# A change to a kernel

A Trainium2 kernel in raw Bass. Each change is traced through the code before it is run; then its result is given, and at the end why.

## The inputs

From the reference program:

~~~python
D_MODEL = 1024
BATCH = 1
SEQ = 256
DEPTH = 2
CHUNK = 64
N_A_LAYERS = DEPTH // 2
N_B_LAYERS = DEPTH - N_A_LAYERS
HEAD_DIM = 64
SB_HEADS = D_MODEL // HEAD_DIM
SB_BLOCK = 128
SW_Q_HEADS = D_MODEL // HEAD_DIM
SW_KV_HEADS = max(1, SW_Q_HEADS // 8)
SW_WINDOW = 128
SW_WINDOW_CHUNKS = SW_WINDOW // CHUNK
ROPE_THETA = 10000.0
N_GROUPS = 4
EXPERTS_PER_GROUP = 8
TOP_K_IN_GROUP = 2
EXPERT_FF = D_MODEL // 2
RMS_EPS = 1e-6
NEG_INF = -1e30
kernel_name = "yoco_stickbreak_swa_sink_hmoe"
_drawn_inputs = setup_inputs
def setup_inputs(seed: int = 0) -> dict:
    key = jax.random.key(seed)
    ks = jax.random.split(key, 20)
    f32 = jnp.float32
    D, NA, NB, L = D_MODEL, N_A_LAYERS, N_B_LAYERS, DEPTH
    G, Eg, F = N_GROUPS, EXPERTS_PER_GROUP, EXPERT_FF
    def nrm(k, shape, scale):
        return jax.random.normal(k, shape, f32) * scale
    def gain(k, shape):
        return 1.0 + 0.02 * jax.random.normal(k, shape, f32)
    sb_w = SB_HEADS * HEAD_DIM
    q_w = SW_Q_HEADS * HEAD_DIM
    kv_w = 2 * SW_KV_HEADS * HEAD_DIM
    return {
        "x": jax.random.normal(ks[0], (BATCH, SEQ, D), f32),
        "a_norm": gain(ks[1], (NA, D)),
        "a_w_qkv": nrm(ks[2], (NA, D, 3 * sb_w), D ** -0.5),
        "a_w_o": nrm(ks[3], (NA, sb_w, D), sb_w ** -0.5),
        "kv_norm": gain(ks[4], (D,)),
        "kv_w": nrm(ks[5], (D, kv_w), D ** -0.5),
        "b_norm": gain(ks[6], (NB, D)),
        "b_w_q": nrm(ks[7], (NB, D, q_w), D ** -0.5),
        "b_sinks": nrm(ks[8], (NB, SW_Q_HEADS), 0.5),
        "b_w_o": nrm(ks[9], (NB, q_w, D), q_w ** -0.5),
        "ffn_norm": gain(ks[10], (L, D)),
        "moe_w_group": nrm(ks[11], (L, D, G), D ** -0.5),
        "moe_b_group": nrm(ks[12], (L, G), 0.01),
        "moe_w_router": nrm(ks[13], (L, D, G, Eg), D ** -0.5),
        "moe_b_router": nrm(ks[14], (L, G, Eg), 0.01),
        "moe_w_gate": nrm(ks[15], (L, G, Eg, D, F), D ** -0.5),
        "moe_w_up": nrm(ks[16], (L, G, Eg, D, F), D ** -0.5),
        "moe_w_down": nrm(ks[17], (L, G, Eg, F, D), F ** -0.5),
        "final_norm": gain(ks[18], (D,)),
    }
def setup_inputs(seed=0):
    import zlib
    import numpy as np
    out = dict(_drawn_inputs(seed))
    spreads = {}
    factors = {'kv_norm': 3.284,
     'b_norm': 7.267,
     'b_sinks': 8.0,
     'moe_b_router': 3.561,
     'final_norm': 2.909}
    for name, (base, spread) in spreads.items():
        noise = np.random.default_rng([zlib.crc32(name.encode()), seed]).standard_normal(out[name].shape)
        drawn = base * np.exp(spread * noise) if base else spread * noise
        out[name] = __import__('jax').numpy.asarray(drawn.astype(out[name].dtype))
    for name, factor in factors.items():
        out[name] = (out[name] * factor).astype(out[name].dtype)
    return out
~~~

## The kernel

This version passes the check below. Parts that the changes do not touch are left out, as marked.

~~~python
from contextlib import ExitStack
import numpy as np
import concourse.bass as bass
from concourse import mybir
F32 = mybir.dt.float32
BF16 = mybir.dt.bfloat16
I32 = mybir.dt.int32
U32 = mybir.dt.uint32
ALU = mybir.AluOpType
ACT = mybir.ActivationFunctionType
AX = mybir.AxisListType
P = 128
SEQ, D = 256, 1024
T = SEQ // P
KD = D // P
DH = 64
HEADS = D // DH
PAIRS = HEADS // 2
KVH = 2
CHUNK = 64
NCH = SEQ // CHUNK
NG, NE = 4, 8
EXP = NG * NE
NPAD = 8
NLOG = NPAD + EXP
FF = D // 2
CAP = 32
QUAD = P // CAP
RING = 12
SLOT = 4096
SLOTS_GROUP = 3 * NE
N_A, N_B = 8, 5
WARM_START = 6
WARM_LAST = (3, 3, 3)
EPS = 1e-6
FAR = 10000.0
SCALE = DH ** -0.5
N_THR = SEQ // CAP - 1
N_GAIN = 5
A_ID = 0
A_GAIN = A_ID + P
A_REST = A_GAIN + N_GAIN * KD
A_IOTA = A_REST
A_THR = A_IOTA + CAP
A_ROUTER = A_THR + 8
A_BIAS = A_ROUTER + 2 * KD * NLOG
N_FIXED = A_BIAS + 2 * NLOG
A_TRI = N_FIXED
N_TRI = 4 * P
A_ROPE = A_TRI + N_TRI
C_COS, C_SIN, C_SINK = 0, T * DH, 2 * T * DH
N_ROPE = C_SINK + PAIRS
N_SMALL = A_ROPE + N_ROPE
SCR_A, SCR_B = 8, 4
A_AT = (0, 1, 2, 3, 4, 5, 6, 7)
B_AT = (10, 0, 1, 2, 3)
MOE_AT = (2 * (10, 11, 0, 1, 2, 3, 4, 5, 8, 9, 6, 7), 2 * (8, 9, 6, 7, 10, 11, 0, 1, 4, 5, 2, 3))
FREE_LAP = (9, 10, 11, 12, 13, 13, 14, 15, 16, 16, 17, 18)
def bc(ap, axis, n):
    shape = list(ap.shape)
    assert shape[axis] == 1
    shape[axis] = n
    return ap.broadcast_to(shape)
def in_slots(w, cols):
    w = np.asarray(w)[..., cols]
    k = w.shape[-2] // P
    return np.moveaxis(w.reshape(w.shape[:-2] + (k, P, w.shape[-1])), -3, -2)
def attention_slots(qkv, o):
    slots = [in_slots(qkv, slice(2 * D + 512 * i, 2 * D + 512 * (i + 1))) for i in range(2)]
    for i in range(4):
        cols = np.r_[256 * i:256 * (i + 1), D + 256 * i:D + 256 * (i + 1)]
        slots.append(in_slots(qkv, cols))
    slots += [in_slots(o, slice(512 * i, 512 * (i + 1))) for i in range(2)]
    return np.stack([a.reshape(P, SLOT) for a in slots])
def window_slots(kv, q, o):
    first = np.zeros((P, SLOT), np.float32)
    first[:, 0:KD * 256] = in_slots(kv, slice(0, 256)).reshape(P, -1)
    slots = [first]
    for w in (q, o):
        slots += [in_slots(w, slice(512 * i, 512 * (i + 1))).reshape(P, SLOT) for i in range(2)]
    return np.stack(slots)
def expert_slots(gate, up, down):
    both = np.stack([in_slots(gate, slice(None)), in_slots(up, slice(None))], 3)
    both = both.reshape(NG, NE, P, 2, 2, KD // 2, FF).transpose(0, 1, 4, 2, 3, 5, 6)
    last = in_slots(down, slice(None)).reshape(NG, NE, 1, P, SLOT)
    both = both.reshape(NG, NE, 2, P, SLOT)
    return np.concatenate([both, last], 2).reshape(NG * SLOTS_GROUP, P, SLOT)
# ... lines 88 to 109 left out
    half = DH // 2
# ... lines 111 to 118 left out
def build(nc, x, small_in, w_a, w_moe0, w_b, w_moe1, final_norm, out):
    w_moe = (w_moe0, w_moe1)
    ctx = ExitStack()
    with ctx:
        def sb(name, shape, dt=F32):
            return ctx.enter_context(nc.sbuf_tensor(name, shape, dt))
        def sem(name):
            return ctx.enter_context(nc.semaphore(name))
# ... lines 127 to 138 left out
        ss = sb("ss", [P, 3, T])
        npass = sb("npass", [P, 2], I32)
        cnt = sb("cnt", [P, 2])
        expo = sb("expo", [P, 1])
        ps = ctx.enter_context(nc.psum_tensor("ps", [P, 8, 512], F32))
        ident = par[:, A_ID:A_ID + P]
# ... lines 145 to 149 left out
        xg = xT
        def cutter(flat, size):
            at = [0]
            def cut(n):
                at[0] += n
                assert at[0] <= size
                return flat[:, at[0] - n:at[0]]
            return cut
        cut = cutter(ring[:, SCR_A:SCR_A + 2, :].rearrange("p b n -> p (b n)"), 2 * SLOT)
        v_rows = cut(T * D).rearrange("p (t n) -> p t n", t=T)
# ... lines 160 to 167 left out
        cut = cutter(ring[:, SCR_B:SCR_B + 2, :].rearrange("p b n -> p (b n)"), 2 * SLOT)
        q_rows = cut(T * D).rearrange("p (t n) -> p t n", t=T)
# ... lines 170 to 178 left out
            "p (t h a d) -> p t h a d", t=T, h=KVH, a=2)
        ropes = oT[:, 2:6, :].rearrange("p t n -> p (t n)").rearrange("p (b n) -> p b n", b=2)
        pT = xT[:, :, :].rearrange("p k n -> p (k n)").rearrange(
            "p (b m n) -> p b m n", b=2, m=PAIRS)
        flat_o = oT[:, :, :].rearrange("p k n -> p (k n)")
        cut = cutter(flat_o, KD * SEQ)
        yq = cut(D)
        selg = cut(T * NE * CAP).rearrange("p (t n) -> p t n", t=T)
        selT = cut(2 * T * P).rearrange("p (q t n) -> p q t n", q=2, t=T)
        tiny = cutter(flat_o, D)
        logit = tiny(T * NLOG).rearrange("p (t n) -> p t n", t=T)
        gtop8 = tiny(T * 8).rearrange("p (t n) -> p t n", t=T)
        etop8 = tiny(T * 8).rearrange("p (t n) -> p t n", t=T)
        esel = tiny(T * 8).rearrange("p (t n) -> p t n", t=T)
        goh = tiny(T * NG).rearrange("p (t n) -> p t n", t=T)
        gexp = tiny(T * NG).rearrange("p (t n) -> p t n", t=T)
        gsum = tiny(T)
        oh = tiny(2 * T * NE).rearrange("p (r t n) -> p r t n", r=2, t=T)
        prod = tiny(T * EXP).rearrange("p (t g e) -> p t g e", t=T, g=NG)
        e2 = tiny(T)
        w12 = tiny(2 * T).rearrange("p (r t) -> p r t", r=2)
        wsum = tiny(T * NE).rearrange("p (t n) -> p t n", t=T)
        msum = tiny(T * NE).rearrange("p (t n) -> p t n", t=T)
        thr = tiny(8)
        fgain = ring[:, MOE_AT[1][12], 0:D]
        flat_x = xT[:, :, :].rearrange("p k n -> p (k n)").rearrange("p (t n) -> p t n", t=T)
        acc = ps[:, 0:4, :].rearrange("p (t h) n -> p t h n", t=T)
        B_GU, B_Y, B_HT, B_SEL = 4, 5, 6, 7
        B_XG = (B_SEL, B_Y)
        first_in = sem("first_in")
        landed = [sem(f"landed{i}") for i in range(RING)]
        freed = sem("freed")
        x_in = [sem(f"x_in{t}") for t in range(T)]
# ... lines 212 to 218 left out
        squared = sem("squared")
# ... lines 220 to 270 left out
        selt_psum = sem("selt_psum")
        selt_done = sem("selt_done")
# ... lines 273 to 276 left out
        silu_done = sem("silu_done")
        hact_done = sem("hact_done")
        ht_psum = sem("ht_psum")
        ht_done = sem("ht_done")
        y_psum = sem("y_psum")
        y_act = sem("y_act")
        y_dve = sem("y_dve")
        summed = [sem(f"summed{t}") for t in range(T)]
        added = [sem(f"added{t}") for t in range(T)]
        counted = sem("counted")
        stored = sem("stored")
        block = ctx.enter_context(nc.Block())
        WO_BANKS = ((0, 1, 2, 3), (7, 2, 3, 7))
        PER = [[MOE_AT[l].count(b) for b in range(RING)] for l in range(2)]
        IN_A = [A_AT.count(b) for b in range(RING)]
        IN_B = [B_AT.count(b) for b in range(RING)]
        def slot(b):
            return ring[:, b, :]
        def wait_a(eng, i):
            eng.wait_ge(landed[A_AT[i]], 16)
        def wait_b(eng, i, its):
            b = B_AT[i]
            eng.wait_ge(landed[b], its * (16 * PER[0][b]) + 16 * (IN_A[b] + 1))
        def wait_m(eng, layer, s, its, lit):
            b = MOE_AT[layer][s]
            here = 16 * (IN_A[b] + layer * IN_B[b] + MOE_AT[layer][0:s].count(b) + 1)
            if layer == 0:
                eng.wait_ge(landed[b], lit * (16 * PER[0][b]) + here)
            else:
                eng.wait_ge(landed[b], its * (16 * PER[0][b]) + lit * (16 * PER[1][b]) + here)
        def rows_stand(eng, n, t):
            if n == 0:
                eng.wait_ge(x_in[t], 16)
            elif n % 2:
                eng.wait_ge(h_done, 4 * (n // 2) + 2 * (t + 1))
            else:
                eng.wait_ge(added[t], 2)
        def sums_stand(eng, t, its):
            eng.wait_ge(summed[t], its * 4)
        def passes(eng, layer, before, group, peel=False):
            def groups(first, r):
                with nc.Fori(first, NG, engines=[eng.engine], hint_back_edge=True) as g:
                    lit = g if r is None else eng.snap(r * NG + g)
                    group(g, eng.snap(lit + before), lit)
            if peel:
                group(0, before, 0)
                groups(1, None)
                eng.wait_ge(routed, layer + 1)
                n = eng.value_load(npass[0:1, layer:layer + 1], min_val=1, max_val=SEQ // CAP)
                with eng.If(n > 1):
                    with eng.Fori(1, n) as r:
                        groups(0, r)
                with eng.Else():
                    eng.nop()
                return n
            bound = eng.alloc_register(f"bound{layer}")
            eng.reg_mov(bound, 1)
            with nc.Fori(0, bound, engines=[eng.engine]) as r:
                groups(0, r)
                eng.wait_ge(routed, layer + 1)
                n = eng.value_load(npass[0:1, layer:layer + 1], min_val=1, max_val=SEQ // CAP)
                eng.reg_mov(bound, n)
            return n
        @block.sync
        def _(sp_):
            def load(b, src, its=0, used=0, n=SLOT):
                if isinstance(its, int):
                    if its * SLOTS_GROUP + used:
                        sp_.wait_ge(freed, its * SLOTS_GROUP + used)
                else:
                    sp_.wait_ge(freed, its * SLOTS_GROUP + used)
                sp_.dma_start(slot(b)[:, 0:n], src[:, 0:n]).then_inc(landed[b], 16)
            sp_.dma_start(h[:, 0, :], x[0, 0:P, :]).then_inc(x_in[0], 16)
            sp_.dma_start(par[:, 0:A_REST], small_in[:, 0:A_REST]).then_inc(const_in, 16)
            sp_.dma_start(h[:, 1, :], x[0, P:2 * P, :]).then_inc(x_in[1], 16)
            half = SLOT // 2
            sp_.dma_start(slot(0)[:, 0:half], w_a[0, :, 0:half]).then_inc(first_in, 16)
            sp_.dma_start(slot(0)[:, half:SLOT], w_a[0, :, half:SLOT]).then_inc(landed[0], 16)
            load(1, w_a[1])
            sp_.dma_start(tri, small_in[:, A_TRI:A_TRI + N_TRI]).then_inc(tri_in, 16)
            sp_.dma_start(par[:, A_REST:N_FIXED], small_in[:, A_REST:N_FIXED]).then_inc(params_in, 16)
            for i in range(2, N_A):
                load(A_AT[i], w_a[i])
            def load_group(layer, g, its, lit):
                for s in range(SLOTS_GROUP):
                    used = s + 1
                    if layer == 1:
                        used = FREE_LAP[s] if isinstance(lit, int) and s < RING else s + 1 + N_B + 1
                    src = w_moe[layer][bass.ds(g * SLOTS_GROUP + s, 1)].rearrange("a p n -> (a p) n")
                    load(MOE_AT[layer][s], src, its, used)
            def load_layer(layer, before):
                return passes(sp_, layer, before,
                              lambda g, its, lit: load_group(layer, g, its, lit), peel=True)
            n1 = load_layer(0, 0)
            its = sp_.snap(n1 * NG)
            for i in range(N_B):
                load(B_AT[i], w_b[i], its, MOE_AT[0].index(B_AT[i]) + 1, KD * 256 if i == 0 else SLOT)
                if i == 2:
                    sp_.wait_ge(freed, its * SLOTS_GROUP + MOE_AT[0].index(SCR_B + 1) + 1)
                    sp_.dma_start(angles_sinks, small_in[:, A_ROPE:N_SMALL]).then_inc(rope_in, 16)
            n2 = load_layer(1, its)
            sp_.wait_ge(freed, sp_.snap((n1 + n2) * NG) * SLOTS_GROUP + N_B + 1 + 1)
            sp_.dma_start(fgain, bc(final_norm.rearrange("(a n) -> a n", a=1), 0, P)
                          ).then_inc(fgain_in, 16)
            for i in range(2 * T):
                t, r = i // 2, slice(D // 2 * (i % 2), D // 2 * (i % 2 + 1))
                sp_.wait_ge(out_done, i + 1)
                sp_.dma_start(out[0, P * t:P * (t + 1), r], h[:, t, r]).then_inc(stored, 16)
            sp_.wait_ge(stored, 16 * 2 * T)
        @block.gpsimd
        def _(pool):
# ... lines 388 to 392 left out
            def norm(n):
                for t in range(T):
                    pool.wait_ge(squared, T * n + t + 1)
                    one = slice(t, t + 1)
                    nc.gpsimd.tensor_scalar(ss[:, 1, one], ss[:, 0, one], 1.0 / D, EPS, ALU.mult, ALU.add
# ... lines 398 to 401 left out
            def free(done, count):
                pool.wait_ge(done, count)
                pool.sem_inc(freed, 1)
            def free_experts(layer, before):
                pool.wait_ge(counted, layer + 1)
                nc.gpsimd.tensor_copy(npass[:, layer:layer + 1], cnt[:, 1:2]).then_inc(routed, 1)
                def free_group(g, it, lit):
                    for e in range(NE):
                        for done in (gu_half, gu_psum, y_psum):
                            free(done, it * NE + (e + 1))
                return passes(pool, layer, before, free_group)
# ... lines 413 to 422 left out
            nc.gpsimd.tensor_copy(counting[:, 0, :], strict)
            nc.gpsimd.tensor_scalar(counting[:, 1, :], nones, -1.0, None, ALU.mult).then_inc(prepared, 1)
            pool.wait_ge(prepared, 1)
            for i in range(2):
# ... lines 427 to 449 left out
            norm(4)
        @block.scalar
        def _(act):
            after_attention = ps[:, 5:7, :].rearrange("p b n -> p (b n)")
            def square(n, t, its=None):
                rows = h[:, t, :]
                if n == 4:
                    sums_stand(act, t, its)
                    rows = acc[:, t, :, :].rearrange("p h n -> p (h n)")
                else:
                    rows_stand(act, n, t)
                if n in (1, 3) and t:
                    act.wait_ge(squared, T * n + t)
                unread = (v_rows[:, t, :], after_attention, q_rows[:, t, :], after_attention,
                          flat_x[:, t, :])[n]
                nc.scalar.activation(unread, rows, ACT.Square,
                                     accum_out=ss[:, 0, t:t + 1]).then_inc(squared, 1)
            def store_transposed(n, t, gains):
                act.wait_ge(xt_psum, T * n + t + 1)
                for gi, dst in gains:
                    src = ps[:, 2 * t, :].rearrange("p (k q) -> p k q", k=4)
                    if gi is None:
                        last = nc.scalar.activation(dst[:, 0:4, P * t:P * (t + 1)], src, ACT.Copy)
                        continue
                    for k in range(4):
                        last = nc.scalar.activation(dst[:, k, P * t:P * (t + 1)], src[:, k, :], ACT.Copy,
                                                    scale=gain[:, gi, k:k + 1])
                last.then_inc(xt_act, 1)
            nc.scalar.memzero(idx8[:, 0, 0, 0:1]).then_inc(y_act, 1)
            for t in range(T):
                square(0, t)
# ... lines 481 to 484 left out
            def qk_store(m):
                act.wait_ge(qk_psum, m + 1)
                b = m % 2
                if m >= 2:
                    act.wait_ge(z_psum, m - 1)
                nc.scalar.activation(qT[:, b, :], ps[:, b, 0:SEQ], ACT.Copy, scale=SCALE)
                nc.scalar.activation(kT[:, b, :], ps[:, b, SEQ:2 * SEQ], ACT.Copy).then_inc(qk_done, 1)
            def exp_w(m):
                act.wait_ge(arg_done, m + 1)
                nc.scalar.activation(wA[:, m % 2, :, :], wA[:, m % 2, :, :], ACT.Exp).then_inc(w_done, 1)
# ... lines 495 to 513 left out
            def moe(layer, before):
                gi = 1 + 3 * layer
                for t in range(T):
                    square(1 + 2 * layer, t)
                    store_transposed(1 + 2 * layer, t, [(None, xT)])
                act.wait_ge(gsub_done, 2 * layer + 1)
                nc.scalar.activation(gexp[:, :, :], gexp[:, :, :], ACT.Exp).then_inc(gexp_done, 1)
                act.wait_ge(gsub_done, 2 * layer + 2)
                nc.scalar.activation(e2, e2, ACT.Exp).then_inc(gexp_done, 1)
                def group(g, it, lit):
                    for k in range(KD):
                        act.wait_ge(xg_psum, it * KD + (k + 1))
                        nc.scalar.activation(xg[:, k, :], ps[:, B_XG[k % 2], 0:NE * CAP], ACT.Copy,
                                             scale=gain[:, gi, k:k + 1]).then_inc(xg_done, 1)
                    for e in range(NE):
                        b = e % 2
                        if e == 1:
                            act.wait_ge(selt_psum, it + 1)
                            nc.scalar.activation(selT.rearrange("p q t n -> p (q t n)"), ps[:, B_SEL, :],
                                                 ACT.Copy).then_inc(selt_done, 1)
                        act.wait_ge(gu_psum, it * NE + (e + 1))
                        nc.scalar.activation(sil[:, b, :], ps[:, B_GU, 0:P], ACT.Silu
                                             ).then_inc(silu_done, 1)
                        act.wait_ge(ht_psum, it * NE + (e + 1))
                        nc.scalar.activation(hT[:, b, :], ps[:, B_HT, 0:P], ACT.Copy).then_inc(ht_done, 1)
                        act.wait_ge(y_psum, it * NE + (e + 1))
                        r0 = CAP * (e % QUAD)
                        for c in (2, 3):
                            last = nc.scalar.activation(
                                yq[r0:r0 + CAP, 256 * c:256 * (c + 1)],
                                ps[CAP * c:CAP * (c + 1), B_Y, 0:256], ACT.Copy)
                        last.then_inc(y_act, 1)
                return passes(act, layer, before, group)
            n1 = moe(0, 0)
            its = act.snap(n1 * NG)
            for t in range(T):
                sums_stand(act, t, its)
                nc.scalar.activation(h[:, t, 0:D // 2], acc[:, t, 0, :], ACT.Copy).then_inc(added[t], 1)
            for t in range(T):
                store_transposed(2, t, [(2, xTkv), (3, xT)])
            for t in range(T):
                square(2, t)
            act.wait_ge(zeroed, 2)
            def store_q(i):
                act.wait_ge(qt_psum, i + 1)
                t, m0 = i // 2, 4 * (i % 2)
                nc.scalar.activation(qbd[0:DH, m0:m0 + 4, :, 0, :],
                                     ps[0:DH, i, :].rearrange("p (m c q) -> p m c q", m=4, c=2),
                                     ACT.Copy, scale=SCALE).then_inc(qt_act, 1)
            def exp_scores(c):
                b = c % 2
# ... lines 565 to 600 left out
        def _(dve):
            chain = [0]
            def link(ins):
                chain[0] += 1
                ins.then_inc(vchain, 1)
                dve.wait_ge(vchain, chain[0])
            def mark(ins):
                chain[0] += 1
                ins.then_inc(vchain, 1)
                return chain[0]
            V = nc.vector
            def store_transposed(n, gains):
                for t in range(T):
                    dve.wait_ge(xt_psum, T * n + t + 1)
                    for gi, dst in gains:
                        src = ps[:, 2 * t + 1, :].rearrange("p (k q) -> p k q", k=4)
                        d = dst[:, 4:8, P * t:P * (t + 1)]
                        if gi is None:
                            last = V.tensor_copy(d, src)
                        else:
                            last = V.tensor_tensor(d, src, bc(gain[:, gi, 4:8].unsqueeze(2), 2, P), ALU.mult)
                    last.then_inc(xt_dve, 1)
            V.memset(cnt[:, :], 0.0).then_inc(y_dve, 1)
            for t in range(T):
                dve.wait_ge(rstd_done, t + 1)
                V.tensor_scalar(v_rows[:, t, :], h[:, t, :], ss[:, 2, t:t + 1], None, ALU.mult
                                ).then_inc(xn_done, 1)
            dve.wait_ge(const_in, 16)
            store_transposed(0, [(0, xT)])
            for i in range(4):
                t, half = i % 2, i // 2
                dve.wait_ge(v_psum, i + 1)
                V.tensor_copy(v_rows[:, t, 512 * half:512 * (half + 1)], ps[:, 4 + i, :]).then_inc(v_done, 1)
            dve.wait_ge(params_in, 16)
            dve.wait_ge(tri_in, 16)
            def both(c):
                return bc(c.unsqueeze(1), 1, 2)
# ... lines 638 to 666 left out
            def add_attention(layer, i):
                r = slice(512 * (i % 2), 512 * (i % 2 + 1))
                dve.wait_ge(wo_psum, 4 * layer + i + 1)
                V.tensor_tensor(h[:, i // 2, r], h[:, i // 2, r], ps[:, WO_BANKS[layer][i], :], ALU.add
                                ).then_inc(h_done, 1)
            for i in range(4):
                add_attention(0, i)
            def spread(x3, n):
                return bc(x3, 2, n)
            def route(layer):
# ... lines 677 to 713 left out
                dve.wait_ge(gexp_done, 2 * layer + 2)
                dve.wait_ge(vchain, summed)
                product = mark(V.scalar_tensor_tensor(out=w12[:, 0, :], in0=e2, scalar=1.0, in1=gsum,
                                                      op0=ALU.add, op1=ALU.mult))
# ... lines 718 to 721 left out
                def per_group(dst, x3):
                    return V.tensor_tensor(dst.rearrange("p t (g e) -> p t g e", g=NG),
                                           bc(goh[:, :, :].unsqueeze(3), 3, NE),
                                           bc(x3.unsqueeze(2), 2, NG), ALU.mult)
# ... lines 726 to 746 left out
                V.tensor_scalar(thr[:, 0:N_THR], par[:, A_THR:A_THR + N_THR], cnt[:, 0:1], 1.0,
                                ALU.is_lt, ALU.add, accum_out=cnt[:, 1:2]).then_inc(counted, 1)
                dve.wait_ge(vchain, placed)
            def moe(layer, before):
                store_transposed(1 + 2 * layer, [(None, xT)])
                route(layer)
                def group(g, it, lit):
                    cols = bass.ds(g * NE, NE)
                    def by_expert(rows):
                        return rows.rearrange("p (e s) -> p e s", e=NE)
                    def chosen_rows():
                        for t in range(T):
                            last = V.tensor_tensor(by_expert(selg[:, t, :]), bc(iota.unsqueeze(1), 1, NE),
                                                   bc(rank[:, t, cols].unsqueeze(2), 2, CAP), ALU.is_equal)
                        return last
                    chosen_rows().then_inc(sel_done, 1)
                    dve.wait_ge(sel_done, it * 2 + 1)
                    for t in range(T):
                        last = V.tensor_scalar(selg[:, t, :], selg[:, t, :], ss[:, 2, t:t + 1], None,
                                               ALU.mult)
                    last.then_inc(selg_done, 1)
                    dve.wait_ge(xg_psum, it * KD + KD)
                    chosen_rows().then_inc(sel_done, 1)
                    dve.wait_ge(sel_done, it * 2 + 2)
                    for t in range(T):
                        last = V.tensor_tensor(by_expert(selg[:, t, :]), by_expert(selg[:, t, :]),
                                               bc(tokw[:, t, cols].unsqueeze(2), 2, CAP), ALU.mult)
                    last.then_inc(selw_done, 1)
                    V.tensor_scalar(rank[:, :, cols], rank[:, :, cols], float(-CAP), None, ALU.add)
                    for e in range(NE):
                        b = e % 2
                        dve.wait_ge(silu_done, it * NE + (e + 1))
                        V.tensor_tensor(sil[:, b, :], sil[:, b, :], ps[:, B_GU, P:2 * P], ALU.mult
                                        ).then_inc(hact_done, 1)
                        dve.wait_ge(y_psum, it * NE + (e + 1))
                        r0 = CAP * (e % QUAD)
                        for c in (0, 1):
                            last = V.tensor_copy(yq[r0:r0 + CAP, 256 * c:256 * (c + 1)],
                                                 ps[CAP * c:CAP * (c + 1), B_Y, 0:256])
                        last.then_inc(y_dve, 1)
                return passes(dve, layer, before, group)
            n1 = moe(0, 0)
            its = dve.snap(n1 * NG)
            for t in range(T):
                sums_stand(dve, t, its)
                V.tensor_copy(h[:, t, D // 2:D], acc[:, t, 1, :]).then_inc(added[t], 1)
            store_transposed(2, [(2, xTkv), (3, xT)])
            def rope(dst, src, tmp, t, nh):
                hd = DH // 2
                for o, i, c0, c in ((dst, src, C_COS, slice(0, DH)),
                                    (tmp[:, :, 0:hd], src[:, :, hd:DH], C_SIN, slice(0, hd)),
                                    (tmp[:, :, hd:DH], src[:, :, 0:hd], C_SIN, slice(hd, DH))):
                    angles = angles_sinks[:, c0 + DH * t + c.start:c0 + DH * t + c.stop]
                    last = V.scalar_tensor_tensor(out=o, in0=i, scalar=ss[:, 2, t:t + 1],
                                                  in1=bc(angles.unsqueeze(1), 1, nh),
                                                  op0=ALU.mult, op1=ALU.mult)
                return last
# ... lines 804 to 811 left out
            def store_q(i):
                dve.wait_ge(qt_psum, i + 1)
                t, m0 = i // 2, 4 * (i % 2)
                V.tensor_scalar(qbd[DH:P, m0:m0 + 4, :, 1, :],
                                ps[DH:P, i, :].rearrange("p (m c q) -> p m c q", m=4, c=2),
                                SCALE, None, ALU.mult).then_inc(qt_dve, 1)
            def scored(c):
                b = 2 - 2 * (c % 2)
                w = CHUNK if c == 0 else 2 * CHUNK
                return ps[:, b:b + 2, :].rearrange("p x (m k) -> p (x m) k", m=4)[:, :, 0:w], w
# ... lines 822 to 830 left out
            def normalise(c):
                b = c % 2
                _, w = scored(c)
                dve.wait_ge(p_exp, c + 1)
                link(V.tensor_tensor(sumB[:, b, :], sumB[:, b, :], esB[:, b, :], ALU.add))
                link(V.reciprocal(sumB[:, b, :], sumB[:, b, :]))
                V.tensor_tensor(pB[:, b, :, 0:w], pB[:, b, :, 0:w],
                                bc(sumB[:, b, :].unsqueeze(2), 2, w), ALU.mult).then_inc(p_done, 1)
            def store_o(c):
                dve.wait_ge(ob_psum, c + 1)
                V.tensor_copy(oT[:, :, CHUNK * c:CHUNK * (c + 1)],
                              ps[:, 6, :].rearrange("p (m q) -> p m q", m=PAIRS)).then_inc(ob_done, 1)
# ... lines 843 to 882 left out
            for i in range(1, 4):
                add_attention(1, i)
            moe(1, its)
            dve.wait_ge(fgain_in, 16)
            for t in range(T):
                dve.wait_ge(rstd_done, T * 4 + t + 1)
                for half in range(2):
                    r = slice(D // 2 * half, D // 2 * (half + 1))
                    V.scalar_tensor_tensor(out=h[:, t, r], in0=acc[:, t, half, :], scalar=ss[:, 2, t:t + 1],
                                           in1=fgain[:, r], op0=ALU.mult, op1=ALU.mult
                                           ).then_inc(out_done, 1)
        @block.tensor
        def _(pe):
            MM = nc.tensor.matmul
            def warm(bank, count):
                for _ in range(count):
                    MM(ps[:, bank, 2 * P:4 * P], ident, par[:, 0:2 * P], start=True, stop=True)
            def transpose_rows(n):
                src = v_rows if n == 0 else h
                for t in range(T):
                    if n == 0:
                        pe.wait_ge(xn_done, t + 1)
                    else:
                        rows_stand(pe, n, t)
                    for k in range(KD):
                        last = nc.tensor.transpose(ps[:, 2 * t + k // 4, P * (k % 4):P * (k % 4 + 1)],
                                                   src[:, t, P * k:P * (k + 1)], ident)
                    last.then_inc(xt_psum, 1)
            def xt_stands(n, t):
                pe.wait_ge(xt_act, T * n + t + 1)
                pe.wait_ge(xt_dve, T * n + t + 1)
            pe.wait_ge(zeroed, 1)
            for _ in range(WARM_START):
                MM(ps[:, 7, 0:SEQ], qT[:, 0, 0:P], qT[:, 0, :], start=True, stop=True)
            pe.wait_ge(const_in, 16)
            transpose_rows(0)
# ... lines 919 to 947 left out
            for i in range(PAIRS + 3):
# ... lines 949 to 966 left out
                if 0 <= i - 1 < PAIRS:
# ... lines 968 to 970 left out
                    if m < 2:
                        pe.wait_ge(v_done, 2 * b + 2 if b == 0 else 4)
                    else:
                        pe.wait_ge(arg_done, m - 1)
# ... lines 975 to 1027 left out
            def moe(layer, before):
                transpose_rows(1 + 2 * layer)
                pe.wait_ge(prepared, 1)
                for t in range(T):
                    xt_stands(1 + 2 * layer, t)
                    for k in range(KD):
                        last = MM(ps[:, 4, 64 * t:64 * t + NLOG], xT[:, k, P * t:P * (t + 1)],
                                  wr[:, layer, k, :], start=k == 0, stop=k == KD - 1)
                last.then_inc(lg_psum, 1)
                def start_sums(t):
                    for half in range(2):
                        MM(acc[:, t, half, :], ident, h[:, t, D // 2 * half:D // 2 * (half + 1)], start=True,
                           stop=False, skip_group_check=True)
                start_sums(0)
                pe.wait_ge(member_done, layer + 1)
                for t in range(T + 1):
                    for u in range(min(t + 1, T)):
                        last = MM(ps[:, 5, EXP * t:EXP * (t + 1)], counting[:, 0 if u == t else 1, :],
                                  member[:, u, :], start=u == 0, stop=u == min(t, T - 1))
                last.then_inc(rank_psum, 1)
                start_sums(1)
                def combine(it, q):
                    pe.wait_ge(y_act, it * NE + (QUAD * (q + 1) + 1))
                    pe.wait_ge(y_dve, it * NE + (QUAD * (q + 1) + 1))
                    if q == 0:
                        pe.wait_ge(selt_done, it + 1)
                    for i in range(4):
                        t, half = i // 2, i % 2
                        MM(acc[:, t, half, :], selT[:, q, t, :], yq[:, 512 * half:512 * (half + 1)],
                           start=False, stop=False, skip_group_check=True).then_inc(summed[t], 1)
                def group(g, it, lit):
                    pe.wait_ge(selg_done, it + 1)
                    def gather(ks):
                        for k in ks:
                            if k >= 2:
                                pe.wait_ge(xg_done, it * KD + (k - 1))
                            for t in range(T):
                                last = MM(ps[:, B_XG[k % 2], 0:NE * CAP], h[:, t, P * k:P * (k + 1)],
                                          selg[:, t, :], start=t == 0, stop=t == T - 1)
                            last.then_inc(xg_psum, 1)
                    def gate_up(e, half):
                        s = 3 * e + half
                        wait_m(pe, layer, s, before, lit)
                        w = slot(MOE_AT[layer][s]).rearrange("p (u k f) -> p u k f", u=2, k=4)
                        for k in range(4):
                            for j in range(4):
                                kk = 4 * half + k
                                last = MM(ps[CAP * j:CAP * (j + 1), B_GU, 0:2 * P].rearrange(
                                              "p (u f) -> p u f", u=2),
                                          xg[:, kk, CAP * e:CAP * (e + 1)],
                                          w[:, :, k, P * j:P * (j + 1)],
                                          start=kk == 0, stop=kk == KD - 1, skip_group_check=True)
                        last.then_inc(gu_psum if half else gu_half, 1)
                    def keep_warm(e, i):
                        if e == NE - 1:
                            warm(B_SEL, WARM_LAST[i])
                    gather(range(KD // 2))
                    pe.wait_ge(xg_done, it * KD + KD // 2)
                    gate_up(0, 0)
                    gather(range(KD // 2, KD))
                    def transpose_shares():
                        pe.wait_ge(selw_done, it + 1)
                        for q in range(2):
                            for t in range(T):
                                last = nc.tensor.transpose(ps[:, B_SEL, P * (2 * q + t):P * (2 * q + t + 1)],
                                                           selg[:, t, P * q:P * (q + 1)], ident)
                        last.then_inc(selt_psum, 1)
                    pe.wait_ge(xg_done, it * KD + KD)
                    for e in range(NE):
                        b = e % 2
                        if e == 1:
                            transpose_shares()
                        if e:
                            keep_warm(e, 0)
                            gate_up(e, 0)
                            keep_warm(e, 1)
                        gate_up(e, 1)
                        if e == QUAD:
                            combine(it, 0)
                        pe.wait_ge(hact_done, it * NE + (e + 1))
                        nc.tensor.transpose(ps[:, B_HT, 0:P], sil[:, b, :], ident).then_inc(ht_psum, 1)
                        pe.wait_ge(ht_done, it * NE + (e + 1))
                        pe.wait_ge(y_act, it * NE + (e + 1))
                        pe.wait_ge(y_dve, it * NE + (e + 1))
                        keep_warm(e, 2)
                        wait_m(pe, layer, 3 * e + 2, before, lit)
                        w = slot(MOE_AT[layer][3 * e + 2]).rearrange("p (j n) -> p j n", j=4)
                        for j in range(4):
                            for c in range(4):
                                last = MM(ps[CAP * c:CAP * (c + 1), B_Y, 0:256],
                                          hT[:, b, CAP * j:CAP * (j + 1)],
                                          w[:, j, 256 * c:256 * (c + 1)],
                                          start=j == 0, stop=j == 3, skip_group_check=True)
                        last.then_inc(y_psum, 1)
                    combine(it, 1)
                return passes(pe, layer, before, group)
            n1 = moe(0, 0)
            its = pe.snap(n1 * NG)
            transpose_rows(2)
            def project_q(i, k0=0, k1=KD):
                t, half = i // 2, i % 2
# ... lines 1129 to 1235 left out
def kernel(**inputs):
# ... lines 1237 to 1251 left out
    args = [nc.dram_tensor(n, a.shape, mybir.dt.from_np(a.dtype), kind="ExternalInput").ap()
            for n, a in arrays.items()]
    args.append(nc.dram_tensor("out_0", (1, SEQ, D), F32, kind="ExternalOutput").ap())
# ... lines 1255 to 1258 left out
~~~

## The check

Each version is built for the chip and then run in the instruction-level simulator with its race detector on. The run must end, and the outputs must be finite and agree with the reference within bounds. A version can fail by a data race, a semaphore race, a deadlock, NaN or inf, wrong values, a read of memory that it has not written, or a refusal by the build. The simulator fills memory that was never written with NaN and refuses most reads of bytes that still belong to an earlier tile.

## Change 1, to the kernel above

~~~diff
--- before.py
+++ after.py
@@ -182,10 +182,10 @@
             "p (b m n) -> p b m n", b=2, m=PAIRS)
         flat_o = oT[:, :, :].rearrange("p k n -> p (k n)")
         cut = cutter(flat_o, KD * SEQ)
-        yq = cut(D)
         selg = cut(T * NE * CAP).rearrange("p (t n) -> p t n", t=T)
-        selT = cut(2 * T * P).rearrange("p (q t n) -> p q t n", q=2, t=T)
-        tiny = cutter(flat_o, D)
+        selT = cut(2 * T * P).rearrange("p (x t n) -> p x t n", x=2, t=T)
+        yq = cut(D // 4)
+        tiny = cutter(flat_o[:, D:2 * D], D)
         logit = tiny(T * NLOG).rearrange("p (t n) -> p t n", t=T)
         gtop8 = tiny(T * 8).rearrange("p (t n) -> p t n", t=T)
         etop8 = tiny(T * 8).rearrange("p (t n) -> p t n", t=T)
@@ -202,7 +202,7 @@
         thr = tiny(8)
         fgain = ring[:, MOE_AT[1][12], 0:D]
         flat_x = xT[:, :, :].rearrange("p k n -> p (k n)").rearrange("p (t n) -> p t n", t=T)
-        acc = ps[:, 0:4, :].rearrange("p (t h) n -> p t h n", t=T)
+        acc = ps[:, 0:4, :].rearrange("p c (t n) -> p t c n", t=T)
         B_GU, B_Y, B_HT, B_SEL = 4, 5, 6, 7
         B_XG = (B_SEL, B_Y)
         first_in = sem("first_in")
@@ -280,8 +280,7 @@
         ht_done = sem("ht_done")
         y_psum = sem("y_psum")
         y_act = sem("y_act")
-        y_dve = sem("y_dve")
-        summed = [sem(f"summed{t}") for t in range(T)]
+        summed = sem("summed")
         added = [sem(f"added{t}") for t in range(T)]
         counted = sem("counted")
         stored = sem("stored")
@@ -304,6 +303,10 @@
                 eng.wait_ge(landed[b], lit * (16 * PER[0][b]) + here)
             else:
                 eng.wait_ge(landed[b], its * (16 * PER[0][b]) + lit * (16 * PER[1][b]) + here)
+        def quarters(rows, t, half):
+            return rows[:, t, D // 2 * half:D // 2 * (half + 1)].rearrange("p (c n) -> p c n", c=2)
+        def xt_bank(n, t):
+            return 2 * t + (4 if n == 2 else 0)
         def rows_stand(eng, n, t):
             if n == 0:
                 eng.wait_ge(x_in[t], 16)
@@ -311,8 +314,8 @@
                 eng.wait_ge(h_done, 4 * (n // 2) + 2 * (t + 1))
             else:
                 eng.wait_ge(added[t], 2)
-        def sums_stand(eng, t, its):
-            eng.wait_ge(summed[t], its * 4)
+        def sums_stand(eng, its):
+            eng.wait_ge(summed, its * NE)
         def passes(eng, layer, before, group, peel=False):
             def groups(first, r):
                 with nc.Fori(first, NG, engines=[eng.engine], hint_back_edge=True) as g:
@@ -453,21 +456,22 @@
             after_attention = ps[:, 5:7, :].rearrange("p b n -> p (b n)")
             def square(n, t, its=None):
                 rows = h[:, t, :]
+                unread = (v_rows[:, t, :], after_attention, q_rows[:, t, :], after_attention,
+                          flat_x[:, t, :])[n]
                 if n == 4:
-                    sums_stand(act, t, its)
-                    rows = acc[:, t, :, :].rearrange("p h n -> p (h n)")
+                    sums_stand(act, its)
+                    rows = acc[:, t, :, :]
+                    unread = unread.rearrange("p (c n) -> p c n", c=4)
                 else:
                     rows_stand(act, n, t)
                 if n in (1, 3) and t:
                     act.wait_ge(squared, T * n + t)
-                unread = (v_rows[:, t, :], after_attention, q_rows[:, t, :], after_attention,
-                          flat_x[:, t, :])[n]
                 nc.scalar.activation(unread, rows, ACT.Square,
                                      accum_out=ss[:, 0, t:t + 1]).then_inc(squared, 1)
             def store_transposed(n, t, gains):
                 act.wait_ge(xt_psum, T * n + t + 1)
                 for gi, dst in gains:
-                    src = ps[:, 2 * t, :].rearrange("p (k q) -> p k q", k=4)
+                    src = ps[:, xt_bank(n, t), :].rearrange("p (k q) -> p k q", k=4)
                     if gi is None:
                         last = nc.scalar.activation(dst[:, 0:4, P * t:P * (t + 1)], src, ACT.Copy)
                         continue
@@ -527,9 +531,9 @@
                                              scale=gain[:, gi, k:k + 1]).then_inc(xg_done, 1)
                     for e in range(NE):
                         b = e % 2
-                        if e == 1:
-                            act.wait_ge(selt_psum, it + 1)
-                            nc.scalar.activation(selT.rearrange("p q t n -> p (q t n)"), ps[:, B_SEL, :],
+                        if e % 2:
+                            act.wait_ge(selt_psum, it * (NE // 2) + (e // 2 + 1))
+                            nc.scalar.activation(selT.rearrange("p x t n -> p (x t n)"), ps[:, B_SEL, :],
                                                  ACT.Copy).then_inc(selt_done, 1)
                         act.wait_ge(gu_psum, it * NE + (e + 1))
                         nc.scalar.activation(sil[:, b, :], ps[:, B_GU, 0:P], ACT.Silu
@@ -537,18 +541,13 @@
                         act.wait_ge(ht_psum, it * NE + (e + 1))
                         nc.scalar.activation(hT[:, b, :], ps[:, B_HT, 0:P], ACT.Copy).then_inc(ht_done, 1)
                         act.wait_ge(y_psum, it * NE + (e + 1))
-                        r0 = CAP * (e % QUAD)
-                        for c in (2, 3):
-                            last = nc.scalar.activation(
-                                yq[r0:r0 + CAP, 256 * c:256 * (c + 1)],
-                                ps[CAP * c:CAP * (c + 1), B_Y, 0:256], ACT.Copy)
-                        last.then_inc(y_act, 1)
+                        nc.scalar.activation(yq, ps[:, B_Y, 0:D // 4], ACT.Copy).then_inc(y_act, 1)
                 return passes(act, layer, before, group)
             n1 = moe(0, 0)
             its = act.snap(n1 * NG)
             for t in range(T):
-                sums_stand(act, t, its)
-                nc.scalar.activation(h[:, t, 0:D // 2], acc[:, t, 0, :], ACT.Copy).then_inc(added[t], 1)
+                sums_stand(act, its)
+                nc.scalar.activation(quarters(h, t, 0), acc[:, t, 0:2, :], ACT.Copy).then_inc(added[t], 1)
             for t in range(T):
                 store_transposed(2, t, [(2, xTkv), (3, xT)])
             for t in range(T):
@@ -613,14 +612,14 @@
                 for t in range(T):
                     dve.wait_ge(xt_psum, T * n + t + 1)
                     for gi, dst in gains:
-                        src = ps[:, 2 * t + 1, :].rearrange("p (k q) -> p k q", k=4)
+                        src = ps[:, xt_bank(n, t) + 1, :].rearrange("p (k q) -> p k q", k=4)
                         d = dst[:, 4:8, P * t:P * (t + 1)]
                         if gi is None:
                             last = V.tensor_copy(d, src)
                         else:
                             last = V.tensor_tensor(d, src, bc(gain[:, gi, 4:8].unsqueeze(2), 2, P), ALU.mult)
                     last.then_inc(xt_dve, 1)
-            V.memset(cnt[:, :], 0.0).then_inc(y_dve, 1)
+            V.memset(cnt[:, :], 0.0)
             for t in range(T):
                 dve.wait_ge(rstd_done, t + 1)
                 V.tensor_scalar(v_rows[:, t, :], h[:, t, :], ss[:, 2, t:t + 1], None, ALU.mult
@@ -778,18 +777,12 @@
                         dve.wait_ge(silu_done, it * NE + (e + 1))
                         V.tensor_tensor(sil[:, b, :], sil[:, b, :], ps[:, B_GU, P:2 * P], ALU.mult
                                         ).then_inc(hact_done, 1)
-                        dve.wait_ge(y_psum, it * NE + (e + 1))
-                        r0 = CAP * (e % QUAD)
-                        for c in (0, 1):
-                            last = V.tensor_copy(yq[r0:r0 + CAP, 256 * c:256 * (c + 1)],
-                                                 ps[CAP * c:CAP * (c + 1), B_Y, 0:256])
-                        last.then_inc(y_dve, 1)
                 return passes(dve, layer, before, group)
             n1 = moe(0, 0)
             its = dve.snap(n1 * NG)
             for t in range(T):
-                sums_stand(dve, t, its)
-                V.tensor_copy(h[:, t, D // 2:D], acc[:, t, 1, :]).then_inc(added[t], 1)
+                sums_stand(dve, its)
+                V.tensor_copy(quarters(h, t, 1), acc[:, t, 2:4, :]).then_inc(added[t], 1)
             store_transposed(2, [(2, xTkv), (3, xT)])
             def rope(dst, src, tmp, t, nh):
                 hd = DH // 2
@@ -886,10 +879,12 @@
             dve.wait_ge(fgain_in, 16)
             for t in range(T):
                 dve.wait_ge(rstd_done, T * 4 + t + 1)
+                if t == 0:
+                    dve.wait_ge(squared, T * 4 + T)
                 for half in range(2):
-                    r = slice(D // 2 * half, D // 2 * (half + 1))
-                    V.scalar_tensor_tensor(out=h[:, t, r], in0=acc[:, t, half, :], scalar=ss[:, 2, t:t + 1],
-                                           in1=fgain[:, r], op0=ALU.mult, op1=ALU.mult
+                    gains = fgain[:, D // 2 * half:D // 2 * (half + 1)].rearrange("p (c n) -> p c n", c=2)
+                    V.scalar_tensor_tensor(out=quarters(h, t, half), in0=acc[:, t, 2 * half:2 * half + 2, :],
+                                           scalar=ss[:, 2, t:t + 1], in1=gains, op0=ALU.mult, op1=ALU.mult
                                            ).then_inc(out_done, 1)
         @block.tensor
         def _(pe):
@@ -905,7 +900,7 @@
                     else:
                         rows_stand(pe, n, t)
                     for k in range(KD):
-                        last = nc.tensor.transpose(ps[:, 2 * t + k // 4, P * (k % 4):P * (k % 4 + 1)],
+                        last = nc.tensor.transpose(ps[:, xt_bank(n, t) + k // 4, P * (k % 4):P * (k % 4 + 1)],
                                                    src[:, t, P * k:P * (k + 1)], ident)
                     last.then_inc(xt_psum, 1)
             def xt_stands(n, t):
@@ -1035,8 +1030,8 @@
                                   wr[:, layer, k, :], start=k == 0, stop=k == KD - 1)
                 last.then_inc(lg_psum, 1)
                 def start_sums(t):
-                    for half in range(2):
-                        MM(acc[:, t, half, :], ident, h[:, t, D // 2 * half:D // 2 * (half + 1)], start=True,
+                    for c in range(4):
+                        MM(acc[:, t, c, :], ident, h[:, t, D // 4 * c:D // 4 * (c + 1)], start=t == 0,
                            stop=False, skip_group_check=True)
                 start_sums(0)
                 pe.wait_ge(member_done, layer + 1)
@@ -1046,15 +1041,15 @@
                                   member[:, u, :], start=u == 0, stop=u == min(t, T - 1))
                 last.then_inc(rank_psum, 1)
                 start_sums(1)
-                def combine(it, q):
-                    pe.wait_ge(y_act, it * NE + (QUAD * (q + 1) + 1))
-                    pe.wait_ge(y_dve, it * NE + (QUAD * (q + 1) + 1))
-                    if q == 0:
-                        pe.wait_ge(selt_done, it + 1)
-                    for i in range(4):
-                        t, half = i // 2, i % 2
-                        MM(acc[:, t, half, :], selT[:, q, t, :], yq[:, 512 * half:512 * (half + 1)],
-                           start=False, stop=False, skip_group_check=True).then_inc(summed[t], 1)
+                def combine(it, e):
+                    pe.wait_ge(selt_done, it * (NE // 2) + (e // 2 + 1))
+                    pe.wait_ge(y_act, it * NE + (e + 2))
+                    for t in range(T):
+                        for c in range(4):
+                            r = slice(CAP * c, CAP * (c + 1))
+                            last = MM(acc[:, t, c, :], selT[r, e % 2, t, :], yq[r, :], start=False,
+                                      stop=False, skip_group_check=True)
+                    last.then_inc(summed, 1)
                 def group(g, it, lit):
                     pe.wait_ge(selg_done, it + 1)
                     def gather(ks):
@@ -1080,35 +1075,37 @@
                         last.then_inc(gu_psum if half else gu_half, 1)
                     def keep_warm(e, i):
                         if e == NE - 1:
-                            warm(B_SEL, WARM_LAST[i])
+                            warm(B_HT, WARM_LAST[i])
                     gather(range(KD // 2))
                     pe.wait_ge(xg_done, it * KD + KD // 2)
                     gate_up(0, 0)
                     gather(range(KD // 2, KD))
-                    def transpose_shares():
+                    def transpose_shares(e0):
                         pe.wait_ge(selw_done, it + 1)
-                        for q in range(2):
+                        for x in range(2):
                             for t in range(T):
-                                last = nc.tensor.transpose(ps[:, B_SEL, P * (2 * q + t):P * (2 * q + t + 1)],
-                                                           selg[:, t, P * q:P * (q + 1)], ident)
+                                at = P * (T * x + t)
+                                for c in range(4):
+                                    last = MM(ps[CAP * c:CAP * (c + 1), B_SEL, at:at + P],
+                                              selg[:, t, CAP * (e0 + x):CAP * (e0 + x + 1)], ident,
+                                              start=True, stop=True, skip_group_check=True)
                         last.then_inc(selt_psum, 1)
                     pe.wait_ge(xg_done, it * KD + KD)
                     for e in range(NE):
                         b = e % 2
-                        if e == 1:
-                            transpose_shares()
+                        if e % 2:
+                            transpose_shares(e - 1)
                         if e:
                             keep_warm(e, 0)
                             gate_up(e, 0)
                             keep_warm(e, 1)
                         gate_up(e, 1)
-                        if e == QUAD:
-                            combine(it, 0)
+                        if e:
+                            combine(it, e - 1)
                         pe.wait_ge(hact_done, it * NE + (e + 1))
                         nc.tensor.transpose(ps[:, B_HT, 0:P], sil[:, b, :], ident).then_inc(ht_psum, 1)
                         pe.wait_ge(ht_done, it * NE + (e + 1))
                         pe.wait_ge(y_act, it * NE + (e + 1))
-                        pe.wait_ge(y_dve, it * NE + (e + 1))
                         keep_warm(e, 2)
                         wait_m(pe, layer, 3 * e + 2, before, lit)
                         w = slot(MOE_AT[layer][3 * e + 2]).rearrange("p (j n) -> p j n", j=4)
@@ -1119,7 +1116,7 @@
                                           w[:, j, 256 * c:256 * (c + 1)],
                                           start=j == 0, stop=j == 3, skip_group_check=True)
                         last.then_inc(y_psum, 1)
-                    combine(it, 1)
+                    combine(it, NE - 1)
                 return passes(pe, layer, before, group)
             n1 = moe(0, 0)
             its = pe.snap(n1 * NG)
~~~

### Trace

1. Hunks in order:
   - `selg` moves to flat_o 0:512, `selT` to 512:1024, `yq` shrinks to 1024:1280, and `tiny` moves to 1024:2048.
   - `acc` puts both row tiles t in every bank: bank c of 0..3, columns 256t..256t+255.
   - `y_dve` goes and `summed` becomes one semaphore.
   - New `quarters` and `xt_bank` (banks 4..7 for n=2); `sums_stand` waits `its * NE`.
   - `square(4)` and the copies into h use 3-D views.
   - ACT copies `selT` on each odd e, and copies all of `yq` itself.
   - DVE loses its y copy and its `y_psum` wait; the final scaling first waits `squared`.
   - PE: `start_sums` over c, `combine` per expert, shares per pair, warming in bank 6.

2. SBUF layout. T·NE·CAP = 512 and 2·T·P = 512, so the cutter ends at 1280 of 2048. The tiny cuts sum to logit 80, gtop8 96, etop8 112, esel 128, goh 136, gexp 144, gsum 146, oh 178, prod 242, e2 244, w12 248, wsum 264, msum 280, thr 288. Could a write of `yq` at 1024:1280 hit routing values still in use? ACT writes yq after `y_psum`, which needs `selg_done`, which DVE raises after route's closing `dve.wait_ge(vchain, placed)`. The printed route lines use these temporaries before that. In layer 1, tiny lies over oT[:, 4:8], where attention output stands; the logits need transposes gated on `h_done`, and those sums follow the matmuls that read oT. The body of project_out is left out, but `add_attention` waits `wo_psum`. Ordered.

3. Written-bits in `acc`. `start_sums(0)` issues start=True on banks 0..3, columns 0:256. Each clears the whole bank's bits and sets those of its own columns. `start_sums(1)` uses start=False on columns 256:512, whose bits are clear, so it overwrites, as the Trainium skill's PSUM page describes for groups sharing a bank on disjoint columns. Does anything set those bits in between? The printed rank matmuls go to bank 5. Later combines have start=False and add. A start=True on t=1 would have wiped t=0; `start=t == 0` avoids it. Banks 2 and 3 are now touched earlier, yet the logits loop has already done `xt_stands` for both t, so the ACT and DVE reads of the transposes are over.

4. Arithmetic of one combine. Y leaves expert e as ps[32c+s, bank 5, n] = y[s, 256c+n]. ACT's copy of all 128 partitions keeps that in `yq`. The shares matmul is selg[:, t, 32 columns].T @ ident, a [32, 128] result, placed at partitions 32c for four c. Then `selT[r, e % 2, t, :]` and `yq[r, :]`, both at partition 32c, K=32, M=128, N=256, add into acc[:, t, c, :], which is D columns 256c onward. The start partitions 0/32/64/96 are legal tile positions. Row tiles in one bank are the danger here: the skill's PSUM page says different row tiles may not write one bank at once. Row tile c always goes to bank c for both t, so concurrent ones use different banks.

5. Semaphores at it=0. `y_act` starts at 1 from the memzero. Expert 0: PE waits y_act ≥ 1, issues Y, y_psum 1; ACT copies, y_act 2. At e=1, PE runs `transpose_shares(0)` (selt_psum 1), gate_up, then `combine(0, 0)` waits selt_done ≥ 1 and y_act ≥ 2; ACT at e=1 takes the selT copy first, so both arrive. At e=3, shares(2) gives selt_psum 2, ACT waits 0+1+1=2, and combine(2) waits selt_done 2. At e=7, combine(6) waits 4 and y_act 8; after the loop combine(7) waits 4 and y_act 9. Group 1 starts from 4 and 8. Summed rises 8 a group, matching `its * NE`. No cycle appears.

6. Single-buffered `selT` and `yq`. ACT overwrites selT at e=3 after selt_psum 2. The last readers of pair 0 are combine(0) at e=1 and combine(1) at e=2, issued before shares(2). The TensorE page states that matmuls complete in program order, so selt_psum 2 covers them. ACT overwrites yq for e+1 after y_psum, which follows combine(e) on PE. Across groups, combine(7) precedes the next group's matmuls.

7. Bank 7. Shares(0) follows the gathers; `xg_done` at it·8+8 shows ACT has read bank 7. Shares(2) at e=3 follows combine(1), which waited selt_done 1; shares(6) at e=7 follows combine(5), which waited 3. The next group's gather k=0 follows combine(7), which waited 4; k=1 in bank 5 follows its y_act wait.

8. Warming in bank 6 at e=7. Before gate_up(7, ·), `ht_done` for e=6 has been waited for; the third call follows ht_done 8. It writes columns 256:512 and the next transposes overwrite only what they need. No reader overlaps.

9. DVE lost its `y_psum` wait, so may it overwrite `selg` for the next group while PE still transposes shares? Its last wait is silu_done it·8+8. ACT raises that after gu_psum it·8+8, which PE signals after gate_up(7, 1), itself after shares(6), the last selg reader. Ordered. The `B_GU` reads still precede the next gate_up through hact_done.

10. Removing `.then_inc(y_dve, 1)` from the cnt memset: the increment was waited for only on PE in printed code, after route. Later DVE instructions in the chain follow the memset, and Pool reads cnt after `counted`.

11. Bank sharing after layer 0. ACT reads acc[:, t, 0:2] (banks 0, 1) and DVE acc[:, t, 2:4] (banks 2, 3): disjoint. PE may transpose t=0 after added[0] = 2 while t=1 is still being copied from banks 0..3; `xt_bank` sends it to banks 4..7, which stand idle: combine(7) waited y_act, selt_done, and the e=7 trip waited hact_done and ht_done. Both readers use the same `xt_bank`. What follows is partly left out: project_q and the key/value projection could write a bank of 4..7 before t=1 is drained. Those lines are not printed, so this stays open.

12. At the end, ACT squares read all four banks for t=0 and t=1, while DVE reads the same banks. `dve.wait_ge(squared, T * 4 + T)` is 10, the total of five norms times two, so the ScalarE/VectorE collision is closed. Views are [P, 4, 256] on both sides of square, and [P, 2, 256] for scaling; one PSUM input each on DVE.

13. No printed line yields a fault. The riskiest new access is the next group's `selg` write, closed by `dve.wait_ge(silu_done, it * NE + (e + 1))`. The residual doubt is the unseen use of banks 4..7 after the n=2 transposes, which would be a bank race. The forecast is a pass.

Verdict before the run: it passes the check (chance of passing: 73 in 100).

### Result

The version passed the check. It also gave the right result on a Trainium2 chip.

## Why change 1 passed

A near version failed with a data race:

~~~text
PsumBankConflict: PSUM bank conflict (core 0): PE WRITE(ps) and the earlier Activation READ(ps) both use PSUM bank 0, partitions 0-31, and nothing orders them: the earlier instruction is Activation instruction #211 and engine PE is only synchronized with Activation instructions through #210.
Prior Instruction I-1830 : ACT Activation wait:S[summed]>=R[Activation_tmp_1825] out=[dt.float32@h_set+1024:[[2048, 128], [1, 512]]] in=[dt.float32@ps_set+256:[[4096, 128], [512, 2], [1, 256]], 0, 1, 0] func=ActivationFunctionType.Copy  update:S[added1]++1
[cut]
~~~

From that version to this one:

~~~diff
--- before.py
+++ after.py
@@ -306,4 +306,6 @@
         def quarters(rows, t, half):
             return rows[:, t, D // 2 * half:D // 2 * (half + 1)].rearrange("p (c n) -> p c n", c=2)
+        def xt_bank(n, t):
+            return 2 * t + (4 if n == 2 else 0)
         def rows_stand(eng, n, t):
             if n == 0:
@@ -470,5 +472,5 @@
                 act.wait_ge(xt_psum, T * n + t + 1)
                 for gi, dst in gains:
-                    src = ps[:, 2 * t, :].rearrange("p (k q) -> p k q", k=4)
+                    src = ps[:, xt_bank(n, t), :].rearrange("p (k q) -> p k q", k=4)
                     if gi is None:
                         last = nc.scalar.activation(dst[:, 0:4, P * t:P * (t + 1)], src, ACT.Copy)
@@ -611,5 +613,5 @@
                     dve.wait_ge(xt_psum, T * n + t + 1)
                     for gi, dst in gains:
-                        src = ps[:, 2 * t + 1, :].rearrange("p (k q) -> p k q", k=4)
+                        src = ps[:, xt_bank(n, t) + 1, :].rearrange("p (k q) -> p k q", k=4)
                         d = dst[:, 4:8, P * t:P * (t + 1)]
                         if gi is None:
@@ -899,5 +901,5 @@
                         rows_stand(pe, n, t)
                     for k in range(KD):
-                        last = nc.tensor.transpose(ps[:, 2 * t + k // 4, P * (k % 4):P * (k % 4 + 1)],
+                        last = nc.tensor.transpose(ps[:, xt_bank(n, t) + k // 4, P * (k % 4):P * (k % 4 + 1)],
                                                    src[:, t, P * k:P * (k + 1)], ident)
                     last.then_inc(xt_psum, 1)
~~~

The change puts both row tiles in every bank: `acc = ps[:, 0:4, :].rearrange("p c (t n) -> p t c n", t=T)`. After layer 0, ACT's copy of t=1, `acc[:, t, 0:2, :]`, can therefore still be reading banks 0 and 1 once `added[0]` has reached 2. PE's `rows_stand(pe, 2, 0)` waits only for `added[0]`, so it may transpose t=0 during that copy.

The near version sent this transpose to `2 * t + k // 4`, banks 0 and 1. Its message shows exactly that: a PE write in bank 0 against an ACT read at `ps_set+256` with steps `[512, 2], [1, 256]`, which is `acc[:, 1, 0:2, :]`, updating `added1`. PE was synchronized only through #210, likely the t=0 copy.

In the kernel before the change, row tile t had banks 2t and 2t+1 to itself, the same banks its transposes used, so `added[t]` sufficed. Here `2 * t + (4 if n == 2 else 0)` moves the n=2 transposes to banks 4..7, whose layer 0 readers PE has already waited for (`hact_done`, `y_act`, `ht_done`, `selt_done`). Both readers use the same `xt_bank`.

The rule, from the message and the skill's PSUM page, is that two engines need an order per bank and quadrant, not per address. No chip run of the near version is shown; the page says such an overlap raises an error there.

The trace in hindsight. Step 11 decided it: it placed the t=1 copies in banks 0..3 while PE could already transpose t=0, and closed this with `xt_bank`. That is the overlap the near version's message reports. Step 13 ranked the `selg` write as riskiest, although the near run shows the bank sharing of step 11 was the place that broke.

The doubt step 11 left open, later writers of banks 4..7 in left-out lines, is settled for the simulator by the pass, and the chip run gave the right result. Step 2 rested partly on left-out lines: parts of `route`, and the output projection that it calls `project_out`. Step 3's `start=t == 0` and step 12's `squared` wait of 10 recount correctly.

To carry over. When a change re-slices a PSUM accumulator so that row tiles share banks, recheck every wait that covers one row tile, and ask which other tile's reader still holds the bank that the next write targets.
